# A change to a kernel

A Trainium2 kernel in raw Bass. Each change is traced through the code before it is run; then its result is given, and at the end why.

## The inputs

From the reference program:

~~~python
D_MODEL = 1024
BATCH = 1
SEQ = 512
DEPTH = 2
HEAD_DIM = 64
N_HEADS = D_MODEL // HEAD_DIM
N_MIXERS = 4
GROUP_HEADS = N_HEADS // N_MIXERS
GROUP_WIDTH = GROUP_HEADS * HEAD_DIM
D_FF = 4 * D_MODEL
NORM_EPS = 1e-6
Q_BLOCK = 128
NEG_INF = -1e30
FORCE = 1e30
TINY = 1e-30
N_BUCKETS = 32
MAX_DISTANCE = 128
N_BIAS_HEADS = 3 * GROUP_HEADS
MOBA_BLOCK = 256
MOBA_TOPK = 3
MOBA_Q_CHUNK = 64
NSA_KV_DIM = HEAD_DIM
CMP_LEN = 32
CMP_STRIDE = 16
CMP_HIDDEN = 256
SLC_LEN = 64
SLC_TOPN = 4
WINDOW = 512
DIFF_HALF = HEAD_DIM // 2
SPLIT_SIZES = ((GROUP_WIDTH,) * 3
               + (GROUP_WIDTH,) * 3
               + (GROUP_WIDTH,)
               + (NSA_KV_DIM,) * 6
               + (3 * GROUP_HEADS,)
               + (GROUP_WIDTH,) * 3)
D_IN = sum(SPLIT_SIZES)
D_FF_2 = 2816
D_POOL = 256
POOL_WINDOWS = (2, 4, 8, 16)
POOL_GROUP = D_POOL // len(POOL_WINDOWS)
D_CONV = 256
CONV_WIDTH = 3
NA_HEADS = 8
NA_HEAD_DIM = 64
D_NA = NA_HEADS * NA_HEAD_DIM
def setup_inputs(seed=0):
    out = dict(first_inputs(seed))
    for name, value in second_inputs(seed + 1).items():
        if name != "x":
            out[name + "_2"] = value
    return out
def setup_inputs(seed=0):
    import zlib
    import numpy as np
    out = dict(_drawn_inputs(seed))
    spreads = {}
    factors = {'cmp_pos_k': 23.094,
     'cmp_pos_v': 3.044,
     'diff_lambda': 15.2,
     'pool_scale_2': 3.249,
     'rpb_2': 64.0}
    for name, (base, spread) in spreads.items():
        noise = np.random.default_rng([zlib.crc32(name.encode()), seed]).standard_normal(out[name].shape)
        drawn = base * np.exp(spread * noise) if base else spread * noise
        out[name] = jnp.asarray(drawn.astype(out[name].dtype))
    for name, factor in factors.items():
        out[name] = (out[name] * factor).astype(out[name].dtype)
    return out
~~~

## The kernel

This version passes the check below. Parts that the changes do not touch are left out, as marked.

~~~python
import math
from contextlib import ExitStack
import numpy as np
import concourse.bass as bass
from concourse import mybir
ALU = mybir.AluOpType
ACT = mybir.ActivationFunctionType
AX = mybir.AxisListType
F32 = mybir.dt.float32
F32R = mybir.dt.float32r
P = 128
DEPTH = 2
SEQ = 512
D_MODEL = 1024
NT = SEQ // P
NC = D_MODEL // P
HEAD = 64
# ... lines 18 to 27 left out
CMP_LEN, CMP_STRIDE, CMP_HIDDEN = 32, 16, 256
N_CMP = (SEQ - CMP_LEN) // CMP_STRIDE + 1
CMP_PAD = 32
SLC_LEN, SLC_TOPN = 64, 4
N_SLC = SEQ // SLC_LEN
# ... lines 33 to 36 left out
GRID_H = SEQ // GRID_W
NA_HEADS, NA_PAIRS = 8, 4
# ... lines 39 to 56 left out
R_ATT, R_CMP, R_OUT = 2, 2, NC // SLOTS
R_UP, R_DOWN = PART // SLOTS, NC // SLOTS
# ... lines 59 to 71 left out
GP_SETUP = NC // 2
GP_OUT = 3 * R_ATT * 2
GP_MLP = GP_OUT + NC // 2
GP_PART1 = (PART + NC) // 2
GPS1 = GP_MLP + PARTS1 * GP_PART1
GP_FFN = sum(PARTS2) + len(PARTS2) * NC // 2
GP_PROJ = GP_FFN
GP_NA = GP_PROJ + 2
GP_OUT2 = GP_NA + 2 * NA_PAIRS
GP_FFN2 = GP_OUT2 + NC // 2
GPS2 = GP_FFN2 + GP_FFN
GP_B2 = GP_SETUP + DEPTH * GPS1
SPLITS1, SPLITS2 = 3, 4
SPLIT_B2 = DEPTH * SPLITS1 + 1
(ST_NORM, ST_SB, ST_MB, ST_DF, ST_NSA, ST_NSP, ST_OUT, ST_NORM2, ST_MLP) = (0, 1, 3, 5, 7, 8, 10, 11, 12)
STAGES1 = 13
ST_FINAL = 1 + DEPTH * STAGES1
ST_B2 = ST_FINAL + 1
(ST_FFN1, ST_LN0, ST_PROJ, ST_NA, ST_POOL, ST_OUT2, ST_LN1, ST_FFN2, ST_LN2) = (0, 1, 2, 3, 7, 8, 9, 10, 11)
# ... lines 91 to 107 left out
CONST, CONST_W = columns(ident=P, ones=P, head_ones=P, strict=SEQ, cover=N_SLC, past=NT * N_SLC,
# ... lines 109 to 113 left out
def emit(nc, x_in, weights, const_in, bucket_in, par1_in, par2_in, table_in, rpb_in, out):
    with ExitStack() as ctx:
        def sb(name, shape, dtype=F32):
            return ctx.enter_context(nc.sbuf_tensor(name, shape, dtype))
        def sem(name):
            return ctx.enter_context(nc.semaphore(name))
        bias_scratch = nc.dram_tensor("bias_scratch", (12, P, SEQ + P), F32, kind="Internal").ap()
        xT = sb("xT", [P, NC, SEQ])
        mixT = sb("mixT", [P, NC, SEQ])
# ... lines 123 to 138 left out
        rows = sb("rows", [P, 2, SEQ])
# ... lines 140 to 146 left out
        ident, ones = c("ident"), c("ones")
        space = big[:, :].rearrange("p (f s) -> p f s", s=SEQ)
# ... lines 149 to 184 left out
                    (sel_bias[:, 0, :], sel_bias[:, 1, :]), (flat2(vs_nat), flat2(vw_nat))]
        t5_nsa = side[:, 4:8, :]
        bucket = score[:, :, :].rearrange("p b s -> p (b s)")[0:N_BUCKETS + 1, 0:SEQ + P]
        vec = prob[:, :, :].rearrange("p b s -> p (b s)")[0:12, 0:SEQ + P]
# ... lines 189 to 194 stand in the diff
            assert place2[0] <= 1024
            return small[:, place2[0] - n:place2[0]]
        negmax, denom, recip = bit(STATS), bit(STATS), bit(STATS)
        lam2, lam_one, lam_scale, lam_eps, lam_tmp, subln = bit(2), bit(1), bit(1), bit(1), bit(2), bit(1)
# ... lines 199 to 220 left out
        scp = [bank("score0"), bank("score1")]
        trp = [bank("trans0"), bank("trans1")]
        outp, spare = bank("outp"), bank("spare")
        w_loaded = [sem(f"w_loaded{s}") for s in range(SLOTS)]
        pieces_done = sem("pieces_done")
        evacuated = [sem("evacuated0"), sem("evacuated1")]
        const_loaded, x_loaded, table_loaded = sem("const_loaded"), sem("x_loaded"), sem("table_loaded")
        par_loaded, rpb_loaded = sem("par_loaded"), sem("rpb_loaded")
        split_done = sem("split_done")
        op_raw, op_hi, op_lo, op_lo_pool = sem("op_raw"), sem("op_hi"), sem("op_lo"), sem("op_lo_pool")
        hid_ready, relu_ready = sem("hid_ready"), sem("relu_ready")
        bias_stored, t5_loaded, stored = sem("bias_stored"), sem("t5_loaded"), sem("stored")
# ... lines 233 to 239 stand in the diff
        qk_ready, v_ready = sem("qk_ready"), sem("v_ready")
        v_turned, v_copied = sem("v_turned"), sem("v_copied")
        pair_ready = sem("pair_ready")
        bias_ready = sem("bias_ready")
        scores_ready, biased, exped, normed = sem("scores_ready"), sem("biased"), sem("exped"), sem("normed")
        sel_ready = sem("sel_ready")
        transposed, pt_ready, pv_done = sem("transposed"), sem("pt_ready"), sem("pv_done")
        sb_scores, sb_z, sb_log, sb_arg, sb_prob = (sem("sb_scores"), sem("sb_z"), sem("sb_log"), sem("sb_arg"),
                                                    sem("sb_prob"))
        df_weight, df_sq, df_sum, df_rstd = (sem("df_weight"), sem("df_sq"),
                                                        sem("df_sum"), sem("df_rstd"))
        hid_out, hid_turned, low_cleared = sem("hid_out"), sem("hid_turned"), sem("low_cleared")
        ns_turned, ns_copied, blocks_ready, hid_copied, hid_sq, hid_poly, hid_exp, gelu_ready = (
            sem("ns_turned"), sem("ns_copied"), sem("blocks_ready"), sem("hid_copied"), sem("hid_sq"),
            sem("hid_poly"), sem("hid_exp"), sem("gelu_ready"))
        cmp_kv, cmp_copied, cmp_scores, cmp_shift, cmp_exp, pc_ready, pc_turned, pc_copied, imp_ready = (
            sem("cmp_kv"), sem("cmp_copied"), sem("cmp_scores"), sem("cmp_shift"), sem("cmp_exp"),
            sem("pc_ready"), sem("pc_turned"), sem("pc_copied"), sem("imp_ready"))
        gate_exp = sem("gate_exp")
        silu_ready = sem("silu_ready")
        pooled, pool_mm, pool_done = sem("pooled"), sem("pool_mm"), sem("pool_done")
        out_turned, out_copied = sem("out_turned"), sem("out_copied")
# ... lines 262 to 264 left out
        def settle(eng, *waits):
            waits = [(s, eng.compute_val(value)) for s, value in waits]
            eng.wait_ge(const_loaded, 16)
            for s, value in waits:
                eng.wait_ge(s, value)
        def begin(eng, stage):
            settle(eng, *[(end, stage) for end in (pe_end, act_end, dve_end, pool_end)])
        def finish(eng, end):
            eng.drain().then_inc(end, 1)
        @block.sync
        def _(sp):
            sp.dma_start(const[:, :], const_in).then_inc(const_loaded, 16)
            sp.dma_start(space[:, 0:2 * NT, :].rearrange("p (t h) s -> p t (h s)", t=NT),
# ... lines 278 to 307 left out
        def _(pe):
            def product(slot, rnd, accum, n=NC, hi=opH, lo=opL, ready=None):
                pe.wait_ge(split_done, rnd * SLOTS + slot + 1)
                for k in range(n):
                    if ready is not None:
                        pe.wait_ge(*ready(k))
# ... lines 314 to 316 left out
                    mm = pe.matmul(accum[:, :], wL[:, slot, w], hi[:, k, :], start=False, stop=k == n - 1)
                mm.then_inc(pieces_done, 1)
            def group(j, rnd, gp, n=NC, hi=opH, lo=opL, ready=None):
                pe.wait_ge(evacuated[j % 2], gp + j // 2)
                product(j, rnd, acc[j % 2], n, hi, lo, ready)
            def four(rnd, gp, n=NC, hi=opH, lo=opL, ready=None):
                for j in range(SLOTS):
                    group(j, rnd, gp, n, hi, lo, ready if j == 0 else None)
            def down(rounds, gps, hids, n):
                for r in range(R_DOWN):
                    four(r + rounds, r * 2 + gps, n, hidH, hidL,
                         (lambda k: (hid_ready, hids + k + 1)) if r == 0 else None)
# ... lines 329 to 343 stand in the diff
                mm.then_inc(ln_var, 1)
                finish(pe, pe_end)
            def project(it, rnd, gp, ready=None):
                group(0, rnd, gp, ready=ready)
                group(1, rnd, gp)
                pe.wait_ge(qk_ready, it + 1)
                def rest():
                    pe.wait_ge(v_ready, it + 1)
                    for t in range(NT):
                        mm = pe.transpose(spare[:, t * P:(t + 1) * P], vT[:, t * P:(t + 1) * P], ident)
                    mm.then_inc(v_turned, 1)
                    group(3, rnd, gp)
                    pe.wait_ge(v_copied, it + 1)
                return {1: lambda: group(2, rnd, gp), 2: rest}
            def turn_probs(m, width, tb):
                if m >= 2:
                    pe.wait_ge(pt_ready, tb + m - 1)
                for j in range(width // P):
                    mm = pe.transpose(trp[m % 2][:, j * P:(j + 1) * P], m_prob[0][:, j * P:(j + 1) * P], ident)
                mm.then_inc(transposed, 1)
            m_prob = [None]
            def apply_values(m, tb, hh, t, width, values, first=True, last=True, extra=None):
# ... lines 366 to 370 left out
                for j in range(n):
                    mm = pe.matmul(o, values(j), probT[:, m % 2, j * P:(j + 1) * P],
                                   start=first and extra is None and j == 0, stop=last and j == n - 1)
                mm.then_inc(pv_done, 1)
            def softmax_maps(mb, nb, tb, maps, after={}):
                n = len(maps)
                for i in range(n + 3):
                    if i < n:
# ... lines 379 to 381 left out
                        pe.matmul(scp[i % 2][:, 0:width], q, k, start=True, stop=True).then_inc(scores_ready, 1)
# ... lines 383 to 397 left out
            def stick_breaking(layer, pair):
                it = layer * 6 + pair
                after = project(it, layer * ROUNDS1 + pair + ROUND_SB, layer * GPS1 + pair * 2 + GP_SETUP,
                                op_ready(layer * SPLITS1))
                ub, tb = layer * (2 * U) + pair * U, layer * TRS1 + pair * U + TR_SB
                units = [(hh, t) for hh in range(2) for t in range(NT)]
                for i, (hh, t) in enumerate(units):
                    if i >= 2:
                        pe.wait_ge(sb_z, ub + i - 1)
                    pe.matmul(scp[i % 2][:, 0:(t + 1) * P], q_tile(hh, t), half_of(kT, hh)[:, 0:(t + 1) * P],
# ... lines 408 to 421 left out
            def moba(layer, pair):
                it = layer * 6 + pair + 2
                after = project(it, layer * ROUNDS1 + pair + ROUND_MB,
                                layer * GPS1 + pair * 2 + (GP_SETUP + 2 * R_ATT))
# ... lines 426 to 430 left out
            def differential(layer, pair):
                it = layer * 6 + pair + 4
                after = project(it, layer * ROUNDS1 + pair + ROUND_DF,
                                layer * GPS1 + pair * 2 + (GP_SETUP + 4 * R_ATT))
# ... lines 435 to 438 left out
                for i in range(U + 3):
                    if i < U:
                        hh, t = units[i]
                        for half in range(2):
# ... lines 443 to 446 left out
                            pe.matmul(scp[half][:, 0:(t + 1) * P], qT[at:at + DIFF_HALF, t * P:(t + 1) * P],
# ... lines 448 to 461 left out
            def nsa_select(layer):
                rnd = layer * ROUNDS1 + ROUND_CMP
                for i, to in ((1, acc[0]), (2, acc[1]), (3, spare)):
                    for t in range(NT):
                        mm = pe.transpose(to[:, t * P:(t + 1) * P], side[:, i, t * P:(t + 1) * P], ident)
                    mm.then_inc(ns_turned, 1)
# ... lines 468 to 470 left out
                for n in range(R_CMP * SLOTS):
                    s = n % SLOTS
                    pe.wait_ge(split_done, (rnd + n // SLOTS) * SLOTS + s + 1)
                    for k in range(per):
# ... lines 475 to 477 left out
                        to = scp[0][:, 0:CMP_HIDDEN]
                        pe.matmul(to, flatH[:, b], wH[:, s, w], start=l == 0, stop=False)
                        pe.matmul(to, flatH[:, b], wL[:, s, w], start=False, stop=False)
                        mm = pe.matmul(to, flatL[:, b], wH[:, s, w], start=False, stop=l == CMP_LEN - 1)
                    mm.then_inc(pieces_done, 1)
                settle(pe, (hid_out, layer + 1))
                for h in range(2):
                    mm = pe.transpose(scp[1][:, h * HEAD:(h + 1) * HEAD], rows[0:HEAD, 1, h * P:(h + 1) * P],
                                      ident[0:HEAD, 0:HEAD])
                mm.then_inc(hid_turned, 1)
                pe.wait_ge(gelu_ready, layer * 2 + 2)
                for half in range(2):
                    for h in range(2):
                        pe.matmul(half_of(scp[0], half)[:, 0:N_CMP], p1("w2k")[:, h * HEAD:(h + 1) * HEAD],
                                  gx[:, h, 0:N_CMP], start=h == 0, stop=h == 1)
                for h in range(2):
                    mm = pe.matmul(scp[1][:, 0:HEAD], h1v[:, h, :, :].rearrange("p a b -> p (a b)"),
                                   p1("w2v")[:, h * HEAD:(h + 1) * HEAD], start=h == 0, stop=h == 1)
                mm.then_inc(cmp_kv, 1)
                pe.wait_ge(cmp_copied, layer + 1)
                for t in range(NT):
                    for h in range(HEADS):
                        at = (t * PAIRS + h // 2) * CMP_PAD
                        mm = pe.matmul(trp[h % 2][:, at:at + N_CMP],
                                       half_of(side[:, 4 + h // 2, :], h % 2)[:, t * P:(t + 1) * P],
                                       half_of(kcT, h % 2)[:, 0:N_CMP], start=True, stop=True)
                mm.then_inc(cmp_scores, 1)
                for n, src, to in ((0, pc, trp[1]), (1, pcg, trp[0])):
                    pe.wait_ge(pc_ready, layer * 2 + n + 1)
                    for t in range(NT):
                        mm = pe.transpose(to[:, t * P:(t + 1) * P], src[:, t, :, :].rearrange("p a b -> p (a b)"),
                                          ident)
                    mm.then_inc(pc_turned, 1)
                    if n == 0:
                        pe.wait_ge(pc_copied, layer * 2 + 1)
                        for t in range(NT):
                            mm = pe.matmul(scp[0][:, t * N_SLC:(t + 1) * N_SLC], pcT[:, t * P:(t + 1) * P],
                                           c("cover"), start=True, stop=True)
                        mm.then_inc(imp_ready, 1)
# ... lines 517 to 532 left out
            def neighbourhood(layer, pair):
                it = layer * NA_PAIRS + pair + DEPTH * 6
                after = project(it, layer * ROUNDS2 + pair + (ROUND_B2 + ROUND_NA),
                                layer * GPS2 + pair * 2 + (GP_B2 + GP_NA))
# ... lines 537 to 542 left out
            def ffn(split, rounds, gps, hids):
                for part, (r_gu, n) in enumerate(zip(R_GU, PARTS2)):
                    with pe.Fori(0, r_gu) as r:
                        four(r + rounds, r * 2 + gps, ready=op_ready(split) if part == 0 else None)
                    down(rounds + r_gu, gps + n, hids, n)
                    rounds, gps, hids = rounds + r_gu + R_DOWN, gps + n + NC // 2, hids + n
# ... lines 549 to 551 left out
            for k in range(NC):
                if k >= 2:
                    pe.wait_ge(evacuated[k % 2], k // 2)
                for t in range(NT):
                    at = t * D_MODEL + k * P
                    mm = pe.transpose(acc[k % 2][:, t * P:(t + 1) * P], big[:, at:at + P], ident)
                mm.then_inc(x_turned, 1)
            pe.wait_ge(table_loaded, 32)
# ... lines 560 to 569 stand in the diff
                with pe.Fori(0, PAIRS) as pair:
                    moba(layer, pair)
                with pe.Fori(0, PAIRS) as pair:
                    differential(layer, pair)
                begin(pe, stage + ST_NSA)
                nsa_select(layer)
                with pe.Fori(0, PAIRS) as pair:
                    begin(pe, stage + pair + ST_NSP)
                    nsa_pair(layer, pair)
                with pe.Fori(0, R_OUT) as r:
# ... lines 580 to 586 stand in the diff
                    gps = layer * GPS1 + part * GP_PART1 + (GP_SETUP + GP_MLP)
                    with pe.Fori(0, R_UP) as r:
# ... lines 589 to 602 stand in the diff
                with pe.Fori(0, NA_PAIRS) as pair:
                    neighbourhood(layer, pair)
                begin(pe, stage + ST_POOL)
                for i in range(2):
                    settle(pe, (pooled, layer * 2 + i + 1))
                    for g in range(2):
                        mm = pe.matmul(half_of(scp[i], g)[:, :], half_of(p2("pool_w"), g)[:, i * HEAD:(i + 1) * HEAD],
                                       half_of(score[:, i, :], g), start=True, stop=True)
                    mm.then_inc(pool_mm, 1)
                finish(pe, pe_end)
                with pe.Fori(0, R_OUT) as r:
# ... lines 614 to 623 stand in the diff
                t, half = n // 2, n % 2
                if n >= 2:
                    pe.wait_ge(out_copied, n - 1)
                for k in range(NC // 2):
                    mm = pe.transpose(acc[n % 2][:, k * P:(k + 1) * P],
                                      xT[:, half * NC // 2 + k, t * P:(t + 1) * P], ident)
                mm.then_inc(out_turned, 1)
        @block.scalar
        def _(act):
            def copy(to, src, scale=1.0):
                return act.activation(to, src, ACT.Copy, scale=scale)
            def power(rs, src, scale, eps, n_ready):
                act.activation(rs, src, ACT.Ln, scale=scale, bias=eps)
                act.drain()
                act.activation(rs, rs, ACT.Exp, scale=-0.5).then_inc(n_ready, 1)
            def op_high(src, k, n=None):
                if n is not None:
# ... lines 641 to 648 stand in the diff
                for k in range(NC):
                    op_high(to, k, n)
                finish(act, act_end)
            def layer_norm(n):
                for k in range(NC):
                    act.wait_ge(centred, n * NC + k + 1)
                    act.activation(squares[:, k, :], xT[:, k, :], ACT.Square).then_inc(ln_squared, 1)
                act.wait_ge(ln_var, n + 1)
                power(rows[:, 0, :], scp[1][:, :], 1.0 / D_MODEL, eps_ln, ln_rstd)
            def shift(n, which):
                for k in range(NC):
                    act.wait_ge(ln_scaled, n * NC + k + 1)
                    act.activation(xT[:, k, :], xT[:, k, :], ACT.Identity,
                                   bias=p2("ln_b")[:, which * NC + k:which * NC + k + 1])
                    act.drain()
                    op_high(xT, k)
                finish(act, act_end)
            def project(done, scale, to_side, side_scale, it, by_column=False):
                def out_of(j, to, s, order=None):
                    settle(act, (pieces_done, done + j + 1))
                    src = acc[j % 2][:, :]
                    if by_column and order == "tiles":
                        src = src.rearrange("p (r t c) -> p r t c", r=GRID_H, t=NT)
                        to = to.rearrange("p (t r c) -> p r t c", r=GRID_H, t=NT)
                    elif by_column and order == "columns":
                        src = src.rearrange("p (r c) -> p r c", r=GRID_H)
                        to = to.rearrange("p (c r) -> p r c", r=GRID_H)
                    return copy(to, src, s).then_inc(evacuated[j % 2], 1)
# ... lines 677 to 693 left out
            def softmax_exp(m, width, mb, to):
                act.wait_ge(biased, mb + m + 1)
                act.activation(to[:, 0:width], score[:, m % 2, 0:width], ACT.Exp,
# ... lines 697 to 739 left out
            def differential(layer, pair):
# ... lines 741 to 756 left out
                act.activation(score[:, 0, :], outp[:, :], ACT.Square).then_inc(df_sq, 1)
# ... lines 758 to 760 left out
            def nsa_select(layer):
# ... lines 762 to 771 left out
                copy(rows[0:HEAD, 1, 0:CMP_HIDDEN], scp[0][0:HEAD, 0:CMP_HIDDEN]).then_inc(hid_out, 1)
# ... lines 773 to 777 left out
                act.activation(gt[:, :, 0:N_CMP], gx[:, :, 0:N_CMP], ACT.Square).then_inc(hid_sq, 1)
# ... lines 779 to 807 left out
            def ffn(stage, rounds, count):
                begin(act, stage)
                for r_gu, n in zip(R_GU, PARTS2):
                    with act.Fori(0, r_gu) as r:
                        for j in range(2):
                            settle(act, (pieces_done, r * SLOTS + rounds * SLOTS + 2 * j + 1),
                                   *[(evacuated[1], r * 2 + count)][j:])
                            act.activation(evac[:, j, :], acc[0][:, :], ACT.Silu).then_inc(evacuated[0], 1)
# ... lines 816 to 823 left out
            for k in range(0, NC, 2):
                act.wait_ge(x_turned, k + 1)
                copy(xT[:, k, :], acc[0][:, :]).then_inc(evacuated[0], 1)
# ... lines 827 to 829 left out
            act.drain().then_inc(vec_copied, 1)
            act.wait_ge(vec_copied, 1)
# ... lines 832 to 841 left out
            with act.Fori(0, DEPTH) as layer:
# ... lines 843 to 875 left out
                with act.Fori(0, PARTS1) as part:
                    done = layer * (ROUNDS1 * SLOTS) + part * (R_PART1 * SLOTS) + ROUND_MLP * SLOTS
                    tiles = layer * (PARTS1 * PART) + part * PART
                    for j in range(PART):
# ... lines 880 to 882 left out
                        settle(act, *waits)
                        act.activation(evac[:, j % 2, :], acc[j % 2][:, :], ACT.Relu).then_inc(evacuated[j % 2], 1)
                        act.drain()
                        act.activation(hidH[:, j, :], evac[:, j % 2, :], ACT.Square).then_inc(relu_ready, 1)
# ... lines 887 to 890 left out
            with act.Fori(0, DEPTH) as layer:
# ... lines 892 to 907 left out
                for j in range(SLOTS):
                    act.wait_ge(pieces_done, layer * (ROUNDS2 * SLOTS) + (ROUND_B2 + ROUND_PROJ) * SLOTS + j + 1)
                    copy(side[:, 4 + j, :], acc[j % 2][:, :]).then_inc(evacuated[j % 2], 1)
# ... lines 911 to 941 left out
        def _(dve):
# ... lines 943 to 954 left out
            def op_low(src, n):
                for k in range(0, NC, 2):
                    settle(dve, (op_hi, n * NC + k + 1))
                    dve.tensor_tensor(opL[:, k, :], src[:, k, :], opH[:, k, :].bitcast(F32), ALU.subtract
                                      ).then_inc(op_lo, 1)
            def norm(n, gain, to, at):
                dve.wait_ge(rstd_ready, n + 1)
                for k in range(NC):
                    dve.scalar_tensor_tensor(to[:, k, :], xT[:, k, :], gain[:, k:k + 1], rows[:, 0, :],
                                             ALU.mult, ALU.mult).then_inc(op_raw, 1)
# ... lines 965 to 967 left out
            def layer_norm(n, which, at):
                dve.wait_ge(ln_summed, n + 1)
                for k in range(NC):
                    dve.scalar_tensor_tensor(xT[:, k, :], scp[0][:, :], -1.0 / D_MODEL, xT[:, k, :],
                                             ALU.mult, ALU.add).then_inc(centred, 1)
                dve.drain()
                dve.wait_ge(ln_rstd, n + 1)
                for k in range(NC):
                    dve.scalar_tensor_tensor(xT[:, k, :], xT[:, k, :],
                                             p2("ln_g")[:, which * NC + k:which * NC + k + 1], rows[:, 0, :],
                                             ALU.mult, ALU.mult).then_inc(ln_scaled, 1)
# ... lines 979 to 982 left out
            def bias_map(m, width, mb, bias, selected=None):
# ... lines 984 to 988 left out
                settle(dve, *waits)
                to, src = score[:, m % 2, 0:width], scp[m % 2][:, 0:width]
                if len(bias.shape) == 3:
                    to, src = (a.rearrange("p (k r) -> p k r", r=GRID_H) for a in (to, src))
                dve.tensor_tensor_reduce(to, src, bias, -1.0, 3e38,
                                         ALU.add, ALU.min, negmax[:, m % STATS:m % STATS + 1]).then_inc(biased, 1)
# ... lines 995 to 1010 left out
            def softmax_maps(mb, maps, after={}):
                for i in range(len(maps) + 1):
                    if i < len(maps):
                        width, bias, _, ready = maps[i]
                        bias_map(i, width, mb, bias, ready)
                    if i >= 1:
# ... lines 1017 to 1020 left out
                        dve.tensor_scalar(p, p, recip[:, m % STATS:m % STATS + 1], None, ALU.mult).then_inc(normed, 1)
# ... lines 1022 to 1032 left out
            def stick_breaking(layer, pair):
# ... lines 1034 to 1044 left out
                for hh in range(2):
# ... lines 1046 to 1053 left out
                    dve.tensor_tensor(sb_t[hh], sb_t[hh], sb_z_buf[hh], ALU.add).then_inc(sb_arg, 1)
# ... lines 1055 to 1062 left out
            def differential(layer, pair):
# ... lines 1064 to 1067 left out
                for i in range(U + 1):
# ... lines 1069 to 1072 left out
                    if i >= 1:
# ... lines 1074 to 1083 left out
                        dve.scalar_tensor_tensor(first[:, 0:w], first[:, 0:w], recip[:, m % STATS:m % STATS + 1],
                                                 second[:, 0:w], ALU.mult, ALU.subtract).then_inc(df_weight, 1)
# ... lines 1086 to 1091 left out
            def nsa_select(layer):
# ... lines 1093 to 1118 left out
                dve.tensor_tensor(g, g, x, ALU.mult).then_inc(hid_poly, 1)
# ... lines 1120 to 1155 left out
                dve.tensor_tensor(flat(pc), flat(pc), spread(csum), ALU.mult).then_inc(pc_ready, 1)
                dve.drain()
                dve.tensor_tensor(pcg[:, :, :, 0:N_CMP].rearrange("p t h n -> p (t h) n"), flat(pc),
                                  gates_of(0), ALU.mult).then_inc(pc_ready, 1)
# ... lines 1160 to 1215 left out
            def add_tile(rounds, r, j, scale):
# ... lines 1217 to 1222 left out
                ins.then_inc(evacuated[j % 2], 1)
# ... lines 1224 to 1233 left out
            def ffn(stage, rounds, silu):
                begin(dve, stage)
                for part, (r_gu, n) in enumerate(zip(R_GU, PARTS2)):
                    with dve.Fori(0, r_gu) as r:
                        for j in range(2):
# ... lines 1239 to 1241 left out
                            dve.scalar_tensor_tensor(raw[:, j, :], acc[1][:, :], 0.5, evac[:, j, :], ALU.mult,
                                                     ALU.mult).then_inc(evacuated[1], 1)
# ... lines 1244 to 1261 left out
            for k in range(1, NC, 2):
                dve.wait_ge(x_turned, k + 1)
                dve.tensor_copy(xT[:, k, :], acc[1][:, :]).then_inc(evacuated[1], 1)
# ... lines 1265 to 1277 left out
            with dve.Fori(0, DEPTH) as layer:
# ... lines 1279 to 1296 left out
                dve.tensor_tensor(lam_one, lam_one, lam_scale, ALU.mult)
                dve.tensor_scalar(lam_eps, lam_scale, lam_scale, NORM_EPS, ALU.mult, ALU.mult)
                dve.tensor_tensor(subln, p1("subln"), p1("lam_init")[:, 1:2], ALU.mult)
                norm(layer * 2, p1("norm_attn"), mixT, layer * SPLITS1)
# ... lines 1301 to 1314 left out
                begin(dve, stage + ST_OUT)
                op_low(mixT, layer * SPLITS1 + 1)
                add_out(layer * ROUNDS1 + ROUND_OUT)
                finish(dve, dve_end)
                begin(dve, stage + ST_NORM2)
                norm(layer * 2 + 1, p1("norm_mlp"), mixT, layer * SPLITS1 + 2)
                begin(dve, stage + ST_MLP)
                with dve.Fori(0, PARTS1) as part:
                    rounds = layer * ROUNDS1 + part * R_PART1 + ROUND_MLP
                    tiles = layer * (PARTS1 * PART) + part * PART
                    for j in range(PART):
                        split(rounds + j // SLOTS, j % SLOTS)
                        dve.wait_ge(relu_ready, tiles + j + 1)
                        dve.tensor_tensor(raw[:, j % 2, :], evac[:, j % 2, :], evac[:, j % 2, :], ALU.mult)
# ... lines 1329 to 1332 left out
            begin(dve, ST_FINAL)
            norm(2 * DEPTH, p1("final_norm"), xT, DEPTH * SPLITS1)
            with dve.Fori(0, DEPTH) as layer:
                stage = layer * STAGES2 + ST_B2
                ffn(stage + ST_FFN1, layer * ROUNDS2 + ROUND_B2, layer * (2 * sum(PARTS2)))
                begin(dve, stage + ST_LN0)
                dve.wait_ge(par_loaded, layer * 16 + 16 * (DEPTH + 1))
                layer_norm(layer * 3, 0, layer * SPLITS2 + SPLIT_B2)
# ... lines 1341 to 1354 left out
                for i in range(2):
# ... lines 1356 to 1358 left out
                    for w in POOL_WINDOWS[0:2 * i + 2]:
                        lo, hi = (1, 0) if w == 2 else (w // 4, w // 4)
                        to = 1 if at != 1 else 2
                        span = slice(border // 2, wide - border // 2)
                        dve.tensor_tensor(pads[to][:, span], pads[at][:, span.start - lo:span.stop - lo],
                                          pads[at][:, span.start + hi:span.stop + hi], ALU.add)
                        dve.drain()
                        at = to
                        if w in POOL_WINDOWS[2 * i:2 * i + 2]:
                            g = slice(HEAD * done, HEAD * (done + 1))
                            mean = score[g, i, :]
                            dve.tensor_tensor(mean, pads[at][g, border:border + SEQ],
                                              c("inv_count")[g, i * SEQ:(i + 1) * SEQ], ALU.mult)
# ... lines 1372 to 1375 left out
                for i in range(2):
# ... lines 1377 to 1380 left out
                    dve.tensor_tensor(z[:, 1:SEQ + 1], side[:, 4 + i, :], side[:, 6 + i, :], ALU.mult)
                    dve.drain()
                    y = mixT[:, 2 + i, :]
                    dve.tensor_scalar(y, z[:, 0:SEQ], w[:, 0:1], None, ALU.mult)
                    dve.drain()
                    for k in (1, 2):
                        dve.scalar_tensor_tensor(y, z[:, k:k + SEQ], w[:, k:k + 1], y, ALU.mult, ALU.add)
                        dve.drain()
                    dve.tensor_tensor(y, y, side[:, 2 + i, :], ALU.mult)
                finish(dve, dve_end)
                begin(dve, stage + ST_OUT2)
                op_low(mixT, layer * SPLITS2 + (SPLIT_B2 + 1))
                add_out(layer * ROUNDS2 + (ROUND_B2 + ROUND_OUT2), ALPHA)
                finish(dve, dve_end)
                begin(dve, stage + ST_LN1)
                layer_norm(layer * 3 + 1, 1, layer * SPLITS2 + (SPLIT_B2 + 2))
                ffn(stage + ST_FFN2, layer * ROUNDS2 + (ROUND_B2 + ROUND_FFN2),
                    layer * (2 * sum(PARTS2)) + sum(PARTS2))
                begin(dve, stage + ST_LN2)
# ... lines 1400 to 1405 stand in the diff
            def op_low(src, n):
                for k in range(1, NC, 2):
                    settle(pool, (op_hi, n * NC + k + 1))
                    pool.tensor_tensor(opL[:, k, :], src[:, k, :], opH[:, k, :].bitcast(F32), ALU.subtract
                                       ).then_inc(op_lo_pool, 1)
            def low_stage(stage, src, n):
# ... lines 1412 to 1417 stand in the diff
                low_stage(stage + ST_NORM, mixT, layer * SPLITS1)
                with pool.Fori(0, PAIRS) as pair:
                    idle(stage + pair + ST_SB)
                with pool.Fori(0, 2 * PAIRS) as pair:
                    idle(stage + pair + ST_MB)
                begin(pool, stage + ST_NSA)
                pool.memset(blkL[:, :, :].bitcast(F32), 0.0).then_inc(low_cleared, 1)
                finish(pool, pool_end)
                with pool.Fori(0, PAIRS) as pair:
                    begin(pool, stage + pair + ST_NSP)
                    settle(pool, (t5_loaded, layer * (T5_LOADS * 16) + pair * 16 + (2 * PAIRS * 16 + 32)))
                    mb = layer * MAPS1 + pair * (2 * U) + MAPS_NS
                    def select(n):
# ... lines 1431 to 1434 left out
                        pool.tensor_tensor(
                            sel_bias[:, n % 2, 0:w].rearrange("p (j k) -> p j k", k=SLC_LEN),
                            pair_bias[:, hh, SEQ - w:SEQ].rearrange("p (j k) -> p j k", k=SLC_LEN),
                            sel_neg[:, t, 0:w // SLC_LEN].unsqueeze(2).to_broadcast([P, w // SLC_LEN, SLC_LEN]),
                            ALU.add).then_inc(sel_ready, 1)
# ... lines 1440 to 1452 stand in the diff
                    begin(pool, stage + pair + ST_NA)
                    settle(pool, (rpb_loaded, layer * (GRID_H * 16) + GRID_H * 16))
                    for hh in range(2):
                        rel = rpb_raw[:, bass.ds(pair * 2 + hh, 1)].rearrange("p o r k -> p (o r) k")
                        for to, cols, mask in ((first_bias[:, hh], slice(NA_COLS, NA_REACH), "mask_first"),
                                               (inner_bias[:, hh], slice(0, NA_REACH), "mask_inner"),
                                               (last_bias[:, hh], slice(0, NA_EDGE), "mask_last")):
                            pool.tensor_tensor(to, rel[:, :, cols], c(mask).unsqueeze(1).to_broadcast(list(to.shape)), ALU.add)
# ... lines 1461 to 1469 stand in the diff
    nf = np.maximum(n, 1).astype(np.float32)
    large = exact + (np.log(nf / np.float32(exact)) / np.float32(math.log(MAX_DISTANCE / exact))
                     * np.float32(N_BUCKETS - exact)).astype(np.int32)
    return np.where(n < exact, n, np.minimum(large, N_BUCKETS - 1))
def _constants():
# ... lines 1475 to 1480 left out
    put("ones", np.ones((P, P)))
    put("head_ones", np.kron(np.eye(2), np.ones((HEAD, HEAD))))
# ... lines 1483 to 1528 left out
        both = np.concatenate([g[n][l].reshape(CMP_LEN, HEAD, CMP_HIDDEN).transpose(1, 0, 2)
                               for n in ("cmp_k_w1", "cmp_v_w1")], 0)
# ... lines 1531 to 1565 left out
def _parameters(g):
    a = np.zeros((DEPTH, P, PAR1_W), np.float32)
    b = np.zeros((DEPTH, P, PAR2_W), np.float32)
    def put(to, cols, l, name, v):
        lo, hi = cols[name]
        to[l, :, lo:hi] = v.reshape(P, -1)
# ... lines 1572 to 1615 left out
~~~

## The check

Each version is built for the chip and then run in the instruction-level simulator with its race detector on. The run must end, and the outputs must be finite and agree with the reference within bounds. A version can fail by a data race, a semaphore race, a deadlock, NaN or inf, wrong values, a read of memory that it has not written, or a refusal by the build. The simulator fills memory that was never written with NaN and refuses most reads of bytes that still belong to an earlier tile.

## Change 1, to the kernel above

~~~diff
--- before.py
+++ after.py
@@ -189,6 +189,8 @@
         squares = space[:, 16:16 + NC, :]
         evac = space[:, 24:26, :]
         raw = space[:, 26:28, :]
+        chunk_squares = space[:, 28:30, :]
+        stat = rows[:, 1, :]
         place2 = [0]
         def bit(n):
             place2[0] += n
@@ -233,7 +235,8 @@
         pe_end, act_end, dve_end, pool_end = sem("pe_end"), sem("act_end"), sem("dve_end"), sem("pool_end")
         x_turned, vec_ready, vec_copied, tab_set, zeroed = (sem("x_turned"), sem("vec_ready"), sem("vec_copied"),
                                                             sem("tab_set"), sem("zeroed"))
-        squared, summed, rstd_ready = sem("squared"), sem("summed"), sem("rstd_ready")
+        summed, rstd_ready = sem("summed"), sem("rstd_ready")
+        stat_ready, ln_stat_ready = sem("stat_ready"), sem("ln_stat_ready")
         ln_summed, centred, ln_squared, ln_var, ln_rstd, ln_scaled = (
             sem("ln_summed"), sem("centred"), sem("ln_squared"), sem("ln_var"), sem("ln_rstd"), sem("ln_scaled"))
         lam_dots, lam_exps = sem("lam_dots"), sem("lam_exps")
@@ -329,15 +332,12 @@
             def op_ready(n):
                 return lambda k: ((op_lo, op_lo_pool)[k % 2], n * (NC // 2) + (k // 2 + 1))
             def norm(n):
-                for k in range(NC):
-                    pe.wait_ge(squared, n * NC + k + 1)
-                    mm = pe.matmul(scp[0][:, :], ones, squares[:, k, :], start=k == 0, stop=k == NC - 1)
-                mm.then_inc(summed, 1)
+                settle(pe, (stat_ready, n + 1))
+                pe.matmul(scp[0][:, :], ones, stat, start=True, stop=True).then_inc(summed, 1)
                 finish(pe, pe_end)
             def layer_norm(n):
-                for k in range(NC):
-                    mm = pe.matmul(scp[0][:, :], ones, xT[:, k, :], start=k == 0, stop=k == NC - 1)
-                mm.then_inc(ln_summed, 1)
+                settle(pe, (ln_stat_ready, n + 1))
+                pe.matmul(scp[0][:, :], ones, stat, start=True, stop=True).then_inc(ln_summed, 1)
                 for k in range(NC):
                     pe.wait_ge(ln_squared, n * NC + k + 1)
                     mm = pe.matmul(scp[1][:, :], ones, squares[:, k, :], start=k == 0, stop=k == NC - 1)
@@ -560,10 +560,10 @@
             pe.matmul(scp[0][0:12, 0:SEQ], tab33[:, :], bucket[:, 0:SEQ], start=True, stop=True)
             pe.matmul(scp[1][0:12, 0:P], tab33[:, :], bucket[:, SEQ:SEQ + P], start=True, stop=True
                       ).then_inc(vec_ready, 1)
+            pe.wait_ge(vec_copied, 1)
             finish(pe, pe_end)
             with pe.Fori(0, DEPTH) as layer:
                 stage = layer * STAGES1 + 1
-                begin(pe, stage + ST_NORM)
                 norm(layer * 2)
                 with pe.Fori(0, PAIRS) as pair:
                     stick_breaking(layer, pair)
@@ -580,7 +580,6 @@
                     four(layer * ROUNDS1 + r + ROUND_OUT, layer * GPS1 + r * 2 + (GP_SETUP + GP_OUT),
                          ready=op_ready(layer * SPLITS1 + 1))
                 finish(pe, pe_end)
-                begin(pe, stage + ST_NORM2)
                 norm(layer * 2 + 1)
                 with pe.Fori(0, PARTS1) as part:
                     rounds = layer * ROUNDS1 + part * R_PART1 + ROUND_MLP
@@ -589,14 +588,12 @@
                         four(r + rounds, r * 2 + gps, ready=op_ready(layer * SPLITS1 + 2))
                     down(rounds + R_UP, gps + PART // 2, layer * (PARTS1 * PART) + part * PART, PART)
                 finish(pe, pe_end)
-            begin(pe, ST_FINAL)
             norm(2 * DEPTH)
             with pe.Fori(0, DEPTH) as layer:
                 stage = layer * STAGES2 + ST_B2
                 rounds, gps = layer * ROUNDS2 + ROUND_B2, layer * GPS2 + GP_B2
                 hids = layer * (2 * sum(PARTS2)) + DEPTH * PARTS1 * PART
                 ffn(layer * SPLITS2 + (SPLIT_B2 - 1), rounds, gps, hids)
-                begin(pe, stage + ST_LN0)
                 layer_norm(layer * 3)
                 four(rounds + ROUND_PROJ, gps + GP_PROJ, ready=op_ready(layer * SPLITS2 + SPLIT_B2))
                 finish(pe, pe_end)
@@ -614,10 +611,8 @@
                     four(rounds + r + ROUND_OUT2, gps + r * 2 + GP_OUT2,
                          ready=op_ready(layer * SPLITS2 + (SPLIT_B2 + 1)))
                 finish(pe, pe_end)
-                begin(pe, stage + ST_LN1)
                 layer_norm(layer * 3 + 1)
                 ffn(layer * SPLITS2 + (SPLIT_B2 + 2), rounds + ROUND_FFN2, gps + GP_FFN2, hids + sum(PARTS2))
-                begin(pe, stage + ST_LN2)
                 layer_norm(layer * 3 + 2)
             begin(pe, ST_END)
             for n in range(2 * NT):
@@ -641,8 +636,6 @@
                     act.wait_ge(op_raw, n * NC + k + 1)
                 copy(opH[:, k, :], src[:, k, :]).then_inc(op_hi, 1)
             def norm(n):
-                for k in range(NC):
-                    act.activation(squares[:, k, :], xT[:, k, :], ACT.Square).then_inc(squared, 1)
                 act.wait_ge(summed, n + 1)
                 power(rows[:, 0, :], scp[0][:, :], 1.0 / D_MODEL, eps_norm, rstd_ready)
             def norm_high(n, to):
@@ -1400,6 +1393,28 @@
                 layer_norm(layer * 3 + 2, 2, layer * SPLITS2 + (SPLIT_B2 + 3))
         @block.gpsimd
         def _(pool):
+            def add_chunks(gp, ready, squared):
+                for k in range(NC):
+                    settle(pool, (evacuated[k % 2], gp + (k // 2 + 1)))
+                    pool.drain()
+                    if squared:
+                        to = stat if k == 0 else chunk_squares[:, k % 2, :]
+                        pool.tensor_tensor(to, xT[:, k, :], xT[:, k, :], ALU.mult)
+                        pool.drain()
+                        if k > 0:
+                            pool.tensor_tensor(stat, stat, to, ALU.add)
+                    elif k > 0:
+                        pool.tensor_tensor(stat, xT[:, 0, :] if k == 1 else stat, xT[:, k, :], ALU.add)
+                pool.drain().then_inc(ready, 1)
+            def stat_stage(stage, gp, ready, squared):
+                begin(pool, stage)
+                add_chunks(gp, ready, squared)
+                finish(pool, pool_end)
+            def out_stage(stage, n, gp, ready, squared):
+                begin(pool, stage)
+                op_low(mixT, n)
+                add_chunks(gp, ready, squared)
+                finish(pool, pool_end)
             def idle(stage):
                 finish(pool, pool_end)
             causal = [(t + 1) * P for hh in range(2) for t in range(NT)]
@@ -1412,6 +1427,15 @@
                 begin(pool, stage)
                 op_low(src, n)
                 finish(pool, pool_end)
+            for k in range(NC):
+                pool.wait_ge(evacuated[k % 2], k // 2 + 1)
+                to = stat if k == 0 else chunk_squares[:, k % 2, :]
+                pool.tensor_tensor(to, xT[:, k, :], xT[:, k, :], ALU.mult)
+                pool.drain()
+                if k > 0:
+                    pool.tensor_tensor(stat, stat, to, ALU.add)
+                    pool.drain()
+            pool.drain().then_inc(stat_ready, 1)
             finish(pool, pool_end)
             with pool.Fori(0, DEPTH) as layer:
                 stage = layer * STAGES1 + 1
@@ -1440,13 +1464,15 @@
                     for n in range(U):
                         select(n)
                     finish(pool, pool_end)
-                low_stage(stage + ST_OUT, mixT, layer * SPLITS1 + 1)
+                gps = layer * GPS1 + GP_SETUP
+                out_stage(stage + ST_OUT, layer * SPLITS1 + 1, gps + GP_OUT, stat_ready, True)
                 low_stage(stage + ST_NORM2, mixT, layer * SPLITS1 + 2)
-                idle(stage + ST_MLP)
+                stat_stage(stage + ST_MLP, gps + (GPS1 - NC // 2), stat_ready, True)
             low_stage(ST_FINAL, xT, DEPTH * SPLITS1)
             with pool.Fori(0, DEPTH) as layer:
                 stage = layer * STAGES2 + ST_B2
-                idle(stage + ST_FFN1)
+                gps = layer * GPS2 + GP_B2
+                stat_stage(stage + ST_FFN1, gps + (GP_FFN - NC // 2), ln_stat_ready, False)
                 low_stage(stage + ST_LN0, xT, layer * SPLITS2 + SPLIT_B2)
                 idle(stage + ST_PROJ)
                 with pool.Fori(0, NA_PAIRS) as pair:
@@ -1461,9 +1487,9 @@
                     pool.drain().then_inc(bias_ready, 1)
                     finish(pool, pool_end)
                 idle(stage + ST_POOL)
-                low_stage(stage + ST_OUT2, mixT, layer * SPLITS2 + (SPLIT_B2 + 1))
+                out_stage(stage + ST_OUT2, layer * SPLITS2 + (SPLIT_B2 + 1), gps + GP_OUT2, ln_stat_ready, False)
                 low_stage(stage + ST_LN1, xT, layer * SPLITS2 + (SPLIT_B2 + 2))
-                idle(stage + ST_FFN2)
+                stat_stage(stage + ST_FFN2, gps + (GPS2 - NC // 2), ln_stat_ready, False)
                 low_stage(stage + ST_LN2, xT, layer * SPLITS2 + (SPLIT_B2 + 3))
 def _bucket(n):
     exact = N_BUCKETS // 2
~~~

### Trace

1. The hunks, in order.
 - Views: `chunk_squares = space[:, 28:30, :]` and `stat = rows[:, 1, :]`.
 - Semaphores: `squared` goes; `stat_ready` and `ln_stat_ready` come.
 - PE `norm` and `layer_norm`: eight ones-matmuls into `scp[0]` become one matmul of `stat`, behind a `settle`.
 - PE setup: `pe.wait_ge(vec_copied, 1)` before its `finish`.
 - PE stages: `begin` goes at ST_NORM, ST_NORM2, ST_FINAL, ST_LN0, ST_LN1 and ST_LN2.
 - ACT `norm`: the Square loop goes.
 - Pool: `add_chunks`, `stat_stage`, `out_stage`, a setup loop, and six stage calls replaced or extended.

2. Do the counts of `stat_ready` fit? Setup gives 1; layer 0 gives 2 at ST_OUT and 3 at ST_MLP; layer 1 gives 4 and 5. PE waits `n + 1`: norm(0) on 1, norm(1) on 2, norm(2) on 3, norm(3) on 4, norm(2 * DEPTH) on 5. They agree. `ln_stat_ready` gets FFN1, OUT2, FFN2 = 1, 2, 3, then 4, 5, 6; PE waits `layer * 3 + 1`, `+ 2`, `+ 3`. They agree.

3. Does Pool wait for the right chunk? With SLOTS = 4 and R_OUT = 2, PE waits `gp + r * 2 + j // 2` before group j of round r, so the evacuation of chunk k = 4r + j brings `evacuated[k % 2]` to gp + k // 2 + 1. Pool waits `gp + (k // 2 + 1)`.
 - Setup: the ACT copy of chunk 0 makes evacuated[0] = 1, the DVE copy of chunk 1 makes evacuated[1] = 1, and k = 7 waits for 4 on evacuated[1]. That equals GP_SETUP = NC // 2.
 - ST_OUT: base `layer * GPS1 + GP_SETUP + GP_OUT`, the same as PE's.
 - ST_MLP: the last `down` is the last NC // 2 = 4 of GPS1, so its base is `gps + (GPS1 - 4)`, as passed.
 - FFN1: `ffn` advances by n + 4 per part, total GP_FFN, and the last down begins at GP_FFN - 4, as passed. OUT2 uses GP_OUT2. FFN2 ends at GPS2, with base GPS2 - 4.
 The bases hold for each call.

4. Can another increment meet one of those values? ACT increments `evacuated` for relu and silu, DVE for `add_tile`. PE's `group` waits for the earlier evacuation of a bank before the next product into it, so increments on one semaphore come one at a time. At ST_MLP the last relu tile leaves bank 0 at gp, and only the `add_tile` of chunk 0 can make gp + 1. `ins.then_inc(evacuated[j % 2], 1)` ends `add_tile`; its body is left out, so whether `ins` is the write of xT is not printed. A PSUM accumulation into xT that reads the bank and writes xT in one instruction would serve for both.

5. Are Pool's own dependences ordered? The Trainium skill's GPSIMD page says that consecutive Pool instructions are no barrier between cores, though each core serves its own 16 partitions; these operands are all partition-aligned. Squared, k = 0: `stat` written, drain. k = 1: wait, drain, square into slot 1, drain, add to `stat`. k = 2: drain at the head, slot 0, drain, add. k = 3 rewrites slot 1 after the drain that follows its reader. k = 7: add, then `pool.drain().then_inc(ready, 1)`. Unsquared: k = 0 computes nothing, k = 1 writes x0 + x1, k = 2 drains then adds, k = 7 adds, then the drain increments. Every read of `stat` follows its write, and k = 0 or k = 1 overwrites rather than accumulating on old bytes. Values are the sum of x² and the sum of x, and the ones-matmul then sums over partitions, so the 1 / D_MODEL scales stay right.

6. Operand legality: SBUF operands, F32, a `tensor_tensor` on Pool, no PSUM. `stat` is [128, 512], a full-bank moving operand, with `start=True, stop=True`. Legal.

7. With `begin` gone, what keeps PE's write of `scp[0]` behind old readers?
 - Norm(0): setup's `scp[0][0:12]` and `scp[1][0:12]` are read by ACT before `act.drain().then_inc(vec_copied, 1)`; PE now waits for it. The copying lines themselves are left out.
 - Norm(1): `stat_ready` 2 comes after `begin(pool, stage + ST_OUT)`, which waits for all four end counts through ST_NSP. In ST_OUT the printed work uses `acc` only.
 - Norm(2): `begin(pool, stage + ST_MLP)` waits for `act_end` of ST_NORM2, after ACT's `power` read `scp[0]`.
 - LN0 comes behind `begin(pool, stage + ST_FFN1)`, after the final norm or the previous LN2. LN1 is behind ST_OUT2, after the pool stage's `scp` readers. LN2 is behind ST_FFN2, after LN1's DVE reads.
 `scp[1]` in `layer_norm` is still behind `ln_squared`, which follows `centred`. This closes at those `begin` lines.

8. Is `stat` overwritten while PE reads it? Each PE norm ends with `finish(pe, pe_end)`, whose drain follows the matmul; Pool's next write sits behind a later `begin` that needs that count. The other printed user, ACT's `copy(rows[0:HEAD, 1, 0:CMP_HIDDEN], ...)` at ST_NSA, and PE's transposes of it lie between ST_NORM and ST_OUT, both fenced by `begin`. PE's norm(0) read precedes ST_NORM's end. `rows[:, 0, :]` is disjoint.

9. Does xT change under Pool's reads? At ST_OUT the next xT writer is the MLP `down`, after DVE's `begin` at ST_NORM2, which waits for `pool_end`. At ST_MLP chunk k has had its last add before its wait passes. In LN, DVE centres xT after `ln_summed`, which follows `ln_stat_ready`, which follows Pool's last drain. Closed.

10. Deadlock? `idle` used to give `pool_end` early; `stat_stage` gives it late but once, so counts are unchanged. Within ST_MLP no other engine's printed waits need that stage's `pool_end`. In `out_stage` Pool first does `op_low`, giving PE its odd chunks, and only then waits for evacuations. PE's norm needs `stat_ready` from the stage before, and Pool's part of that needs only PE products already issued. PE's `finish` calls all remain, so `pe_end` may run ahead by one stage, but every begin takes all four counts. No cycle.

11. After the early norm, can PE run into MLP or FFN too soon? `four(..., ready=op_ready(...))` waits on `op_lo` and `op_lo_pool`, incremented behind DVE's and Pool's own `begin` at the norm stage. For LN0, `four(rounds + ROUND_PROJ, ...)` has the same wait. `stick_breaking` writes `scp[0]` after `project` with `op_ready`, which follows ACT's read of it through `rstd_ready`. Closed.

12. Is `space[:, 28:30]` free? Printed neighbours end at `raw = space[:, 26:28, :]`, and x is loaded in blocks 0 to 7. The size of `big` and the views of lines 149 to 184 are left out, so neither the bound nor an alias can be settled. At ST_OUT attention buffers are dead behind `begin`; a persistent or zeroed buffer there would be the exposure, also during setup, where Pool writes with no begin. Nothing printed shows one.

13. Names: `squared` has no remaining printed use outside the parameter of that name; `gps` is defined in both Pool loops before use; `norm` takes an int for the final call, as `begin(dve, ST_FINAL)` already passes an int through `compute_val`. Fine.

14. No fault follows from printed lines. The riskiest new access is PE's write of `scp[0]` without `begin`; `settle(pe, (stat_ready, n + 1))` behind Pool's `begin`, and `vec_copied` for the first, close it. The unprinted room for `chunk_squares` is the remaining doubt. The forecast is a pass.

Verdict before the run: it passes the check (chance of passing: 80 in 100).

### Result

The version passed the check.

## Why change 1 passed

A near version failed with a data race:

~~~text
PsumBankConflict: PSUM bank conflict (core 0): PE WRITE(score0) and the earlier Activation READ(score0) both use PSUM bank 2, partitions 0-31, and nothing orders them: the earlier instruction is Activation instruction #8 and engine PE is only synchronized with Activation instructions through #7.
Prior Instruction I-5902 : ACT Activation wait:S[vec_ready]>=1 out=[dt.float32@big_set+7168:[[16384, 12], [1, 512]]] in=[dt.float32@score0_set:[[512, 12], [1, 512]], 0, 1, 0] func=ActivationFunctionType.Copy 
[cut]
~~~

From that version to this one:

~~~diff
--- before.py
+++ after.py
@@ -561,4 +561,5 @@
             pe.matmul(scp[1][0:12, 0:P], tab33[:, :], bucket[:, SEQ:SEQ + P], start=True, stop=True
                       ).then_inc(vec_ready, 1)
+            pe.wait_ge(vec_copied, 1)
             finish(pe, pe_end)
             with pe.Fori(0, DEPTH) as layer:
~~~

The riskiest place is the first norm. In setup PE writes `scp[0][0:12, 0:SEQ]`, and ACT copies that out of PSUM after `vec_ready`. PE's norm(0) then overwrites the same bank with the `stat` product. In the earlier kernel `begin(pe, stage + ST_NORM)` protected it by waiting for `act_end`. The change removes that `begin`.

The new wait on `stat_ready` is not enough. Pool raises it after waiting on `evacuated`, which ACT raises for its xT chunk copies, before the vec copy. The near version shows the gap: PE's write of score0 meets ACT's `Copy` from score0, I-5902, with PE ordered behind ACT only through instruction #7 while the read is #8. That #7 is the last xT copy is likely.

`pe.wait_ge(vec_copied, 1)` closes it, because ACT raises `vec_copied` on a drain after its copies. It is the only line in which the two versions differ. The rule, from the Trainium skill's PSUM page and the message alike, is that two engines on one bank and quadrant must be ordered. For the later norms Pool's `begin` in `out_stage` or `stat_stage` orders the old readers of `scp[0]` before `stat_ready` or `ln_stat_ready`. No chip run is shown.

The trace in hindsight. The forecast was right. Step 7 decided it: norm(0) rests on `vec_copied`, later norms on Pool's `begin`. Its copying lines were left out; the message now shows that ACT read.

Step 1 is false: "six stage calls replaced or extended". There are five: ST_OUT, ST_MLP, ST_FFN1, ST_OUT2 and ST_FFN2. Nothing later used the count.

Step 12 left the room for `chunk_squares` open. The message prints a row of 16384 for `big_set`, which is 32 blocks of 512, so blocks 28 and 29 fit, if that row is `big`. The pass shows no harmful alias in the simulator.

Step 4 rested on the unseen body of `add_tile`; the pass supports it.

To carry over. When a stage barrier in front of a matmul is replaced by a narrower semaphore, list every earlier reader of that PSUM bank, setup code included, and check that the new chain covers each one.
